# A change to a kernel

A Trainium2 kernel in Tile. Each change is traced through the code before it is run; then its result is given, and at the end why.

## The inputs

From the reference program:

~~~python
D_MODEL = 1024
BATCH = 1
SEQ = 256
DEPTH = 2
HEAD_DIM = 64
D_MIX = D_MODEL
GROUP_W = D_MIX // 4
N_HEADS_A = GROUP_W // HEAD_DIM
N_HEADS_B = GROUP_W // HEAD_DIM
N_GROUPS_C = 4
N_GROUPS_D = 4
MOBA_BLOCK = 256
MOBA_TOPK = 3
QBLOCK = 128
ROPE_THETA = 500000.0
ROPE_DIM = HEAD_DIM // 4
SGU_CHUNK = 128
POOL_WINDOWS = (2, 4, 8, 16)
D_FF = 2816
CONV_WIDTH = 3
DN_ALPHA = (2 * DEPTH) ** 0.25
DN_BETA = (8 * DEPTH) ** -0.25
LN_EPS = 1e-5
IN_SIZES = (GROUP_W, GROUP_W, GROUP_W, GROUP_W, GROUP_W, GROUP_W, N_HEADS_B, GROUP_W, GROUP_W, GROUP_W)
IN_SPLITS = tuple(int(s) for s in np.cumsum(IN_SIZES)[:-1])
N_IN = int(sum(IN_SIZES))
kernel_name = "hybrid_moba_fox_sgu_pool_block"
_drawn_inputs = setup_inputs
def setup_inputs(seed: int = 0) -> dict:
    key = jax.random.key(seed)
    ks = jax.random.split(key, 20)
    L = DEPTH
    nrm = jax.random.normal
    f32 = jnp.float32
    ch = GROUP_W // N_GROUPS_D
    return {
        'x': nrm(ks[0], (BATCH, SEQ, D_MODEL), f32),
        'w_in': nrm(ks[1], (L, D_MODEL, N_IN), f32) * D_MODEL ** -0.5,
        'b_forget': 3.0 + 0.1 * nrm(ks[2], (L, N_HEADS_B), f32),
        'sgu_ln_g': 1.0 + 0.05 * nrm(ks[3], (L, GROUP_W), f32),
        'sgu_ln_b': 0.02 * nrm(ks[4], (L, GROUP_W), f32),
        'sgu_w': nrm(ks[5], (L, N_GROUPS_C, SGU_CHUNK, SGU_CHUNK), f32) * SGU_CHUNK ** -0.5,
        'sgu_b': 1.0 + 0.1 * nrm(ks[6], (L, N_GROUPS_C, SGU_CHUNK), f32),
        'pool_w': nrm(ks[7], (L, N_GROUPS_D, ch, ch), f32) * ch ** -0.5,
        'pool_scale': 1.0 + 0.1 * nrm(ks[8], (L, GROUP_W), f32),
        'w_o': nrm(ks[9], (L, D_MIX, D_MODEL), f32) * D_MIX ** -0.5 * DN_BETA,
        'ln1_g': 1.0 + 0.05 * nrm(ks[10], (L, D_MODEL), f32),
        'ln1_b': 0.02 * nrm(ks[11], (L, D_MODEL), f32),
        'w_up': nrm(ks[12], (L, D_MODEL, 2 * D_FF), f32) * D_MODEL ** -0.5,
        'conv_w': nrm(ks[13], (L, CONV_WIDTH, 2 * D_FF), f32) * CONV_WIDTH ** -0.5,
        'conv_b': 0.02 * nrm(ks[14], (L, 2 * D_FF), f32),
        'w_down': nrm(ks[15], (L, D_FF, D_MODEL), f32) * D_FF ** -0.5 * DN_BETA,
        'ln2_g': 1.0 + 0.05 * nrm(ks[16], (L, D_MODEL), f32),
        'ln2_b': 0.02 * nrm(ks[17], (L, D_MODEL), f32),
    }
def setup_inputs(seed=0):
    import zlib
    import numpy as np
    out = dict(_drawn_inputs(seed))
    spreads = {}
    factors = {'b_forget': 64.0,
     'sgu_ln_g': 8.0,
     'sgu_ln_b': 33.377,
     'sgu_b': 3.328,
     'pool_scale': 2.709,
     'conv_b': 6.606}
    for name, (base, spread) in spreads.items():
        noise = np.random.default_rng([zlib.crc32(name.encode()), seed]).standard_normal(out[name].shape)
        drawn = base * np.exp(spread * noise) if base else spread * noise
        out[name] = __import__('jax').numpy.asarray(drawn.astype(out[name].dtype))
    for name, factor in factors.items():
        out[name] = (out[name] * factor).astype(out[name].dtype)
    return out
~~~

## The kernel

This version passes the check below.

~~~python
import math
from contextlib import ExitStack
import concourse.bass as bass
import concourse.tile as tile
from concourse import mybir
from concourse._compat import with_exitstack
F32 = mybir.dt.float32
F32R = mybir.dt.float32r
AF = mybir.ActivationFunctionType
ALU = mybir.AluOpType
AX = mybir.AxisListType
P = 128
S = 256
DM = 1024
DEPTH = 2
NKT = DM // P
DFF = 2816
NPAIR = DFF // P
HD = 64
ALPHA = (2 * DEPTH) ** 0.25
LN_EPS = 1e-5
MASK = -(2.0**100)
RAWS = 5
UNITS = 9
AHEAD = 4
NTOK = 3
NSKEW_DN = 6
WU = 1040
W2 = 7
YB = 8
O_ORDER = (4, 5, 2, 3, 6, 7, 0, 1)
DOWN_AFTER = {j: (j - 1,) for j in range(6, NPAIR)}
DOWN_AFTER.update({3: (0,), 4: (1, 2), 5: (3, 4), NPAIR: (NPAIR - 1,)})
CW_COS, CW_SIN, CW_ID, CW_TRI, CW_MASK, CW_INV = 0, 512, 1024, 1152, 1408, 1536
CW = 2048
@with_exitstack
def hybrid_block(ctx, tc, x, xT, wA1, wA2, wA3, wZ, wO, wU, wD, lnp, vecs, sguwT, colp, convp, poolw, consts, out):
    nc = tc.nc
    ctx.enter_context(nc.allow_low_precision("float32r parts of an exact split"))
    cpool = ctx.enter_context(tc.tile_pool(name="cpool", bufs=1))
    wpool = ctx.enter_context(tc.tile_pool(name="wpool", bufs=2))
    apool = ctx.enter_context(tc.tile_pool(name="apool", bufs=2))
    ppool = ctx.enter_context(tc.tile_pool(name="ppool", bufs=8, space=bass.MemoryType.PSUM))
    def psum():
        return ppool.tile([P, 512], F32, tag="ps", name="ps")
    cst = cpool.tile([P, CW], F32, name="cst")
    cos2 = cst[:, CW_COS:CW_COS + 512]
    sin2 = cst[:, CW_SIN:CW_SIN + 512]
    ident = cst[:, CW_ID:CW_ID + P]
    tri = cst[:, CW_TRI:CW_TRI + 256]
    inv = cst[:, CW_INV:CW_INV + 512].rearrange("p (g t) -> p g t", g=2)
    ident_r = cpool.tile([P, P], F32R, name="ident_r")
    mask_r = cpool.tile([P, P], F32R, name="mask_r")
    tri_r = cpool.tile([P, 256], F32R, name="tri_r")
    neghalf = cpool.tile([P, 4], F32, name="neghalf")
    stream = []
    index = {}
    def plan(key, src, width):
        index[key] = len(stream)
        stream.append((src, width))
    for l in range(DEPTH):
        for i in range(4):
            plan((l, "A1", i), wA1[l, i], 1024)
        for i in range(2):
            plan((l, "A2", i), wA2[l, i], 1040)
        for i in range(2):
            plan((l, "A3", i), wA3[l, i], 1024)
        for i in range(10):
            plan((l, "Z", i), wZ[l, i], 1024)
        for i, kt in enumerate(O_ORDER):
            plan((l, "O", kt), wO[l, kt], 1024)
        for j in range(NPAIR + 4):
            if j < NPAIR:
                for c in range(2):
                    plan((l, "U", j, c), wU[l, j, c], 1024)
            for kt in DOWN_AFTER.get(j, ()):
                plan((l, "D", kt), wD[l, kt], 1024)
    units = {}
    loaded = {}
    done = {"dma": 0, "split": 0}
    def load_one(pieces=1):
        i = done["dma"]
        src, width = stream[i]
        raw = wpool.tile([P, WU], F32, tag="raw", name="raw", bufs=RAWS)
        n = width // pieces
        for p in range(pieces):
            nc.sync.dma_start(raw[:, p * n:(p + 1) * n], src[:, p * n:(p + 1) * n])
        loaded[i] = raw
        done["dma"] += 1
    def split_one(pieces=1):
        i = done["split"]
        width = stream[i][1]
        while done["dma"] <= i:
            load_one(pieces)
        raw = loaded.pop(i)
        h = wpool.tile([P, WU], F32R, tag="wh", name="wh", bufs=UNITS)
        lo = wpool.tile([P, WU], F32R, tag="wl", name="wl", bufs=UNITS)
        n = width // pieces
        for p in range(pieces):
            ps = slice(p * n, (p + 1) * n)
            nc.scalar.copy(h[:, ps], raw[:, ps])
            nc.vector.tensor_sub(lo[:, ps], raw[:, ps], h[:, ps].bitcast(F32))
        units[i] = (h, lo)
        done["split"] += 1
        while done["dma"] < min(done["split"] + RAWS, len(stream)):
            load_one()
    def weights(key, ahead=AHEAD):
        i = index[key]
        while done["split"] <= min(i + ahead, len(stream) - 1):
            split_one()
        return units[i]
    xTh = cpool.tile([P, NKT, S], F32R, name="xTh")
    xTl = cpool.tile([P, NKT, S], F32R, name="xTl")
    x_sb = [None, None]
    def load_x():
        for m in range(2):
            x_sb[m] = apool.tile([P, DM], F32, tag=f"x{m}", name=f"x{m}", bufs=1)
            nc.sync.dma_start(x_sb[m], x[m * P:(m + 1) * P, :])
    for g, kn in enumerate((1, 1, 2, 4)):
        k0 = (0, 1, 2, 4)[g]
        ks = slice(k0, k0 + kn)
        xt = wpool.tile([P, WU], F32, tag="raw", name="xt", bufs=RAWS)
        xv = xt[:, :kn * S].rearrange("p (k t) -> p k t", k=kn)
        nc.sync.dma_start(xv, xT[:, ks, :])
        if g == 0:
            load_one(2)
        nc.scalar.copy(xTh[:, ks, :], xv)
        nc.vector.tensor_sub(xTl[:, ks, :], xv, xTh[:, ks, :].bitcast(F32))
        if g == 1:
            split_one(2)
        elif g > 1:
            split_one()
    nc.gpsimd.memset(neghalf, -0.5)
    nc.sync.dma_start(cst, consts)
    weights((0, "A1", 3), 0)
    nc.vector.tensor_copy(ident_r, ident)
    nc.vector.tensor_copy(mask_r, cst[:, CW_MASK:CW_MASK + P])
    nc.vector.tensor_copy(tri_r, tri)
    def bcast_rows(src, n):
        return bass.AP(tensor=src.tensor, offset=src.offset, ap=[[0, P], [1, n]])
    lay = {}
    def load_layer(l):
        d = {}
        d["vec"] = apool.tile([P, 516], F32, tag="vec", name="vec", bufs=1)
        nc.sync.dma_start(d["vec"], bcast_rows(vecs[l], 516))
        d["col"] = apool.tile([P, 6], F32, tag="col", name="col")
        nc.sync.dma_start(d["col"], colp[l])
        d["sw"] = apool.tile([P, 4, P], F32, tag="sw", name="sw", bufs=1)
        nc.sync.dma_start(d["sw"], sguwT[l])
        nc.gpsimd.affine_select(out=d["sw"], in_=d["sw"], pattern=[[0, 4], [1, P]], compare_op=ALU.is_ge,
                                fill=0.0, base=0, channel_multiplier=-1)
        d["pw"] = apool.tile([P, 2, P], F32, tag="pw", name="pw", bufs=1)
        nc.sync.dma_start(d["pw"], poolw[l])
        lay[l] = d
    def load_conv(l):
        cv = apool.tile([P, 4, 2 * NPAIR], F32, tag="conv", name="conv", bufs=1)
        nc.sync.dma_start(cv, convp[l])
        lay[l]["conv"] = cv
    def load_ln(l, which):
        t = apool.tile([P, 2, DM], F32, tag="lnp", name="lnp", bufs=1)
        row = lnp[l, which]
        nc.sync.dma_start(t, bass.AP(tensor=row.tensor, offset=row.offset, ap=[[0, P], [DM, 2], [1, DM]]))
        return t
    def layer_norm(m, acc, ln, final):
        r = apool.tile([P, DM], F32, tag="r", name="r", bufs=1)
        st = apool.tile([P, 2, 6], F32, tag="lnst", name="lnst")
        for n in range(2):
            ns = slice(512 * n, 512 * n + 512)
            nc.vector.scalar_tensor_tensor(r[:, ns], x_sb[m][:, ns], ALPHA, acc[n], op0=ALU.mult, op1=ALU.add)
            nc.vector.bn_stats(st[:, n, :], r[:, ns])
        mv = apool.tile([P, 4], F32, tag="mv", name="mv")
        nc.vector.bn_aggr(mv[:, 0:2], st.rearrange("p a b -> p (a b)"))
        nc.gpsimd.tensor_scalar(mv[:, 2:3], mv[:, 1:2], LN_EPS, None, op0=ALU.add)
        nc.gpsimd.tensor_tensor(mv[:, 3:4], mv[:, 2:3], neghalf[:, 0:1], op=ALU.pow)
        xn = apool.tile([P, DM], F32, tag=f"x{m}", name=f"x{m}", bufs=1)
        for n in range(2):
            ns = slice(512 * n, 512 * n + 512)
            nc.vector.scalar_tensor_tensor(r[:, ns], r[:, ns], mv[:, 0:1], ln[:, 0, ns],
                                           op0=ALU.subtract, op1=ALU.mult)
        for n in range(2):
            ns = slice(512 * n, 512 * n + 512)
            nc.vector.scalar_tensor_tensor(xn[:, ns], r[:, ns], mv[:, 3:4], ln[:, 1, ns],
                                           op0=ALU.mult, op1=ALU.add)
            if final:
                nc.sync.dma_start(out[m * P:(m + 1) * P, ns], xn[:, ns])
        x_sb[m] = xn
        def turn(n):
            tp = psum()
            for k in range(4):
                nc.tensor.transpose(tp[:, k * P:(k + 1) * P], xn[:, 512 * n + k * P:512 * n + (k + 1) * P], ident)
            tv = tp.rearrange("p (k t) -> p k t", k=4)
            ks, ms = slice(4 * n, 4 * n + 4), slice(m * P, (m + 1) * P)
            nc.scalar.copy(xTh[:, ks, ms], tv)
            nc.vector.tensor_sub(xTl[:, ks, ms], tv, xTh[:, ks, ms].bitcast(F32))
        return turn
    def y_transposed(ysb, yh, yl):
        tp = psum()
        for m in range(2):
            nc.tensor.transpose(tp[:, m * P:(m + 1) * P], ysb[:, m, :], ident)
        nc.scalar.copy(yh, tp[:, :S])
        nc.vector.tensor_sub(yl, tp[:, :S], yh.bitcast(F32))
    def mixer(l, norm2):
        d = lay[l]
        vec = d["vec"]
        yT = {}
        for kt in range(NKT):
            yh = apool.tile([P, S], F32R, tag="yh", name="yh", bufs=YB)
            yl = apool.tile([P, S], F32R, tag="yl", name="yl", bufs=YB)
            yT[kt] = (yh, yl)
        V, U, VN = [], [], []
        zf = apool.tile([P, 2, 4], F32, tag="zf", name="zf")
        tok = {}
        def tokens(key, m):
            wd, nk = {"A1": (512, 2), "A2": (260, 4), "A3": (256, 4)}[key]
            ms = slice(m * P, (m + 1) * P)
            acc = psum()
            for k in range(NKT):
                h, lo = weights((l, key, k // nk))
                o = (k % nk) * wd
                wh, wl = h[:, o:o + wd], lo[:, o:o + wd]
                a = acc[:, :wd]
                nc.tensor.matmul(a, xTh[:, k, ms], wh, start=(k == 0), stop=False)
                nc.tensor.matmul(a, xTh[:, k, ms], wl, start=False, stop=False)
                nc.tensor.matmul(a, xTl[:, k, ms], wh, start=False, stop=(k == NKT - 1))
            if key == "A1":
                v = apool.tile([P, 512], F32, tag=f"v{m}", name="v", bufs=1)
                nc.scalar.copy(v, acc)
                V.append(v)
            elif key == "A2":
                u = apool.tile([P, S], F32, tag="u", name="u")
                nc.scalar.activation(u, acc[:, :256], AF.Gelu)
                nc.vector.tensor_add(zf[:, m, :], acc[:, 256:260], vec[:, 512:516])
                U.append(u)
            else:
                gv = apool.tile([P, 4, HD], F32, tag="gv", name="gv")
                nc.scalar.activation(gv.rearrange("p g c -> p (g c)"), acc[:, :256], AF.Gelu)
                st = apool.tile([P, 4, 6], F32, tag="sst", name="sst")
                mv = apool.tile([P, 4, 2], F32, tag="smv", name="smv")
                rs = apool.tile([P, 2, 4], F32, tag="srs", name="srs")
                for g in range(4):
                    nc.vector.bn_stats(st[:, g, :], gv[:, g, :])
                for g in range(4):
                    nc.vector.bn_aggr(mv[:, g, :], st[:, g, :])
                nc.gpsimd.tensor_scalar(rs[:, 0, :], mv[:, :, 1], LN_EPS, None, op0=ALU.add)
                nc.gpsimd.tensor_tensor(rs[:, 1, :], rs[:, 0, :], neghalf, op=ALU.pow)
                for g in range(4):
                    nc.vector.tensor_scalar(gv[:, g, :], gv[:, g, :], mv[:, g, 0:1], rs[:, 1, g:g + 1],
                                            op0=ALU.subtract, op1=ALU.mult)
                gf = gv.rearrange("p g c -> p (g c)")
                nc.gpsimd.tensor_mul(gf, gf, vec[:, 0:256])
                nc.gpsimd.tensor_add(gf, gf, vec[:, 256:512])
                VN.append(gv)
        order = (("A1", 0), ("A1", 1), ("A2", 0), ("A2", 1), ("A3", 0), ("A3", 1))
        if norm2 is not None:
            order = (("A1", 0), ("A2", 0), ("A1", 1), ("A2", 1), ("A3", 0), ("A3", 1))
        for i, (key, m) in enumerate(order):
            tokens(key, m)
            if i == 0 and norm2 is not None:
                turn1 = norm2()
            if i == 1 and norm2 is not None:
                turn1(0)
                turn1(1)
        if norm2 is None:
            load_x()
        zz = zf.rearrange("p m h -> p (m h)")
        nz = apool.tile([P, 8], F32, tag="nz", name="nz")
        w = apool.tile([P, 8], F32, tag="w", name="w")
        t1 = apool.tile([P, 8], F32, tag="t1", name="t1")
        s1 = apool.tile([P, 8], F32, tag="s1", name="s1")
        s2 = apool.tile([P, 8], F32, tag="s2", name="s2")
        pl = apool.tile([P, 8], F32, tag="pl", name="pl")
        nlog = apool.tile([P, 2, 4], F32, tag="nlog", name="nlog")
        nlf = nlog.rearrange("p m h -> p (m h)")
        nh = apool.tile([P, 2, 4], F32R, tag="nh", name="nh")
        nl = apool.tile([P, 2, 4], F32R, tag="nl", name="nl")
        cq = apool.tile([P, 2, 4], F32, tag="cq", name="cq")
        def forget_gates():
            nc.vector.scalar_tensor_tensor(nz, zz, -1.0, zz, op0=ALU.mult, op1=ALU.min)
            nc.scalar.activation(w, nz, AF.Exp)
            nc.vector.tensor_scalar(t1, w, 2.0, None, op0=ALU.add)
            nc.vector.reciprocal(t1, t1)
            nc.vector.tensor_mul(s1, w, t1)
            nc.vector.tensor_mul(s2, s1, s1)
            nc.vector.tensor_scalar(pl, s2, 1.0 / 15, None, op0=ALU.mult)
            for c in (13, 11, 9, 7, 5, 3):
                nc.vector.scalar_tensor_tensor(pl, pl, 1.0 / c, s2, op0=ALU.add, op1=ALU.mult)
            nc.vector.scalar_tensor_tensor(pl, pl, 1.0, s1, op0=ALU.add, op1=ALU.mult)
            nc.vector.tensor_scalar(t1, zz, 0.0, None, op0=ALU.min)
            nc.vector.scalar_tensor_tensor(nlf, pl, 2.0, t1, op0=ALU.mult, op1=ALU.subtract)
            nc.vector.tensor_copy(nh, nlog)
            nc.vector.tensor_sub(nl, nlog, nh.bitcast(F32))
        def cumulate():
            cps = psum()
            nc.tensor.matmul(cps[:, 0:4], tri[:, 0:P], nlog[:, 0, :], start=True, stop=True)
            nc.tensor.matmul(cps[:, 4:8], tri[:, P:2 * P], nlog[:, 0, :], start=True, stop=False)
            nc.tensor.matmul(cps[:, 4:8], tri[:, 0:P], nlog[:, 1, :], start=False, stop=True)
            nc.vector.tensor_scalar(cq.rearrange("p m h -> p (m h)"), cps[:, 0:8], -1.0, None, op0=ALU.mult)
        yc = [apool.tile([P, 2, P], F32, tag="yc", name="yc") for _ in range(2)]
        def gating():
            for m in range(2):
                ps = psum()
                for g in range(4):
                    gs = slice(g * HD, (g + 1) * HD)
                    nc.tensor.matmul(ps[:, gs], d["sw"][:, g, :], VN[m][:, g, :], start=True, stop=True)
                for g in range(4):
                    gs = slice(g * HD, (g + 1) * HD)
                    nc.vector.scalar_tensor_tensor(yc[g // 2][:, m, (g % 2) * HD:(g % 2 + 1) * HD], ps[:, gs],
                                                   d["col"][:, g:g + 1], U[m][:, gs], op0=ALU.add, op1=ALU.mult)
        def gating_out():
            for kt in range(2):
                y_transposed(yc[kt], *yT[4 + kt])
        zacc = {}
        def feature(i, c):
            if c == 0:
                zacc[i] = psum()
            h, lo = weights((l, "Z", 2 * i + c))
            a = zacc[i][:, c * S:(c + 1) * S]
            for k in range(NKT):
                wh, wl = h[:, k * P:(k + 1) * P], lo[:, k * P:(k + 1) * P]
                nc.tensor.matmul(a, wh, xTh[:, k, :], start=(k == 0), stop=False)
                nc.tensor.matmul(a, wh, xTl[:, k, :], start=False, stop=False)
                nc.tensor.matmul(a, wl, xTh[:, k, :], start=False, stop=(k == NKT - 1))
        att = {}
        def rotary(i, z_i):
            acc = zacc[z_i]
            z = apool.tile([P, 512], F32, tag="w2", name="zrot", bufs=W2)
            nc.scalar.copy(z, acc)
            sw = apool.tile([P, 512], F32, tag="w2", name="swp", bufs=W2)
            nc.vector.stream_shuffle(sw, z, [(q + 8) % 16 if q < 16 else q for q in range(32)])
            nc.gpsimd.tensor_mul(sw, sw, sin2)
            qk = apool.tile([P, 2, S], F32, tag="w2", name="qk", bufs=W2)
            qf = qk.rearrange("p a t -> p (a t)")
            nc.vector.tensor_mul(qf, acc, cos2)
            nc.vector.tensor_add(qf, qf, sw)
            att[0, i] = {"qk": qk}
        def forget(i, z_i):
            acc = zacc[z_i]
            qk = apool.tile([P, 2, S], F32, tag="w2", name="qk", bufs=W2)
            nc.scalar.mul(qk[:, 0, :], acc[:, :S], HD ** -0.5)
            nc.scalar.copy(qk[:, 1, :], acc[:, S:])
            att[1, i] = {"qk": qk}
        def scores(mx, i):
            t = att[mx, i]
            qk = t["qk"]
            nm = apool.tile([P, 2, 2], F32, tag="nm", name="nm")
            sm = t["sm"] = apool.tile([P, 2, 2], F32, tag="sm", name="sm")
            sc = []
            for hh in range(2):
                rows = slice(hh * HD, (hh + 1) * HD)
                ps = psum()
                sc.append(ps)
                for m in range(2):
                    o, n = (0, P) if m == 0 else (P, 2 * P)
                    a, dg = ps[:, o:o + n], ps[:, o + n - P:o + n]
                    nc.tensor.matmul(a, qk[rows, 0, m * P:(m + 1) * P], qk[rows, 1, 0:n], start=True, stop=False)
                    if mx == 1:
                        for part in (nh, nl):
                            hd = 2 * i + hh
                            nc.tensor.matmul(a, part[:, 0, hd:hd + 1].to_broadcast([P, P]), tri_r[:, 0:n],
                                             start=False, stop=False)
                            if m == 1:
                                nc.tensor.matmul(dg, part[:, 1, hd:hd + 1].to_broadcast([P, P]), tri_r[:, 0:P],
                                                 start=False, stop=False)
                    nc.tensor.matmul(dg, ident_r, mask_r, start=False, stop=True)
                for m in range(2):
                    o, n = (0, P) if m == 0 else (P, 2 * P)
                    nc.vector.reduce_max(nm[:, m, hh:hh + 1], ps[:, o:o + n], axis=AX.X, negate=True)
            if mx == 1:
                cqv = cq[:, :, 2 * i:2 * i + 2]
                nm2 = apool.tile([P, 2, 2], F32, tag="nm2", name="nm2")
                nc.vector.tensor_sub(nm2, nm, cqv)
                nc.vector.tensor_add(nm2, nm2, cqv)
                nm = nm2
            t["pr"] = []
            for hh in range(2):
                pr = apool.tile([P, 384], F32, tag="pr", name="pr", bufs=3)
                for m in range(2):
                    o, n = (0, P) if m == 0 else (P, 2 * P)
                    nc.scalar.activation(pr[:, o:o + n], sc[hh][:, o:o + n], AF.Exp, bias=nm[:, m, hh:hh + 1],
                                         scale=1.0, accum_out=sm[:, m, hh:hh + 1])
                t["pr"].append(pr)
        def turned(mx, i):
            t = att[mx, i]
            t["pt"] = []
            for hh in range(2):
                tp = psum()
                for b in range(3):
                    nc.tensor.transpose(tp[:, b * P:(b + 1) * P], t["pr"][hh][:, b * P:(b + 1) * P], ident)
                pt = apool.tile([P, 384], F32, tag="pt", name="pt")
                nc.scalar.copy(pt, tp[:, :384])
                t["pt"].append(pt)
        def values(mx, i):
            t = att[mx, i]
            yps = psum()
            for hh in range(2):
                pt = t["pt"][hh]
                vs = slice(256 * mx + HD * (2 * i + hh), 256 * mx + HD * (2 * i + hh + 1))
                y0 = yps[:, hh * HD:(hh + 1) * HD]
                y1 = yps[:, P + hh * HD:P + (hh + 1) * HD]
                nc.tensor.matmul(y0, pt[:, 0:P], V[0][:, vs], start=True, stop=True)
                nc.tensor.matmul(y1, pt[:, P:2 * P], V[0][:, vs], start=True, stop=False)
                nc.tensor.matmul(y1, pt[:, 2 * P:3 * P], V[1][:, vs], start=False, stop=True)
            ri = apool.tile([P, 4], F32, tag="ri", name="ri")
            nc.vector.reciprocal(ri, t["sm"].rearrange("p m h -> p (m h)"))
            ysb = t["y"] = apool.tile([P, 2, P], F32, tag="ysb", name="ysb")
            nc.vector.tensor_tensor(ysb.rearrange("p m (h c) -> p (m h) c", h=2),
                                    yps[:, :256].rearrange("p (a c) -> p a c", c=HD),
                                    ri[:, :, None].to_broadcast([P, 4, HD]), op=ALU.mult)
        def attended(mx, i):
            y_transposed(att[mx, i]["y"], *yT[2 * mx + i])
        pool = {}
        def pooling(z_i):
            acc = zacc[z_i]
            W = 16 + S
            pp = apool.tile([P, 2, W], F32, tag="w2", name="pp", bufs=W2)
            nc.gpsimd.memset(pp[:, :, 0:16], 0.0)
            nc.scalar.copy(pp[:, :, 16:], acc.rearrange("p (a t) -> p a t", a=2))
            a2 = apool.tile([P, 2, W], F32, tag="w2", name="a2", bufs=W2)
            a4 = apool.tile([P, 2, W], F32, tag="w2", name="a4", bufs=W2)
            a8 = apool.tile([P, 2, W], F32, tag="w2", name="a8", bufs=W2)
            a16 = a8[:, 1, :]
            a8 = a8[:, 0, :]
            nc.gpsimd.tensor_add(a2[:, :, 1:], pp[:, :, 1:], pp[:, :, :W - 1])
            nc.gpsimd.tensor_add(a4[:, :, 3:], a2[:, :, 3:], a2[:, :, 1:W - 2])
            nc.gpsimd.tensor_add(a8[:, 7:], a4[:, 1, 7:], a4[:, 1, 3:W - 4])
            nc.gpsimd.tensor_add(a16[:, 16:], a8[:, 16:], a8[:, 8:W - 8])
            po = pool["po"] = apool.tile([P, 2, S], F32, tag="w2", name="po", bufs=W2)
            lo, hi = slice(0, HD), slice(HD, P)
            nc.gpsimd.tensor_mul(po[lo, 0, :], a2[lo, 0, 16:], inv[lo, 0, :])
            nc.gpsimd.tensor_mul(po[hi, 0, :], a4[hi, 0, 16:], inv[hi, 0, :])
            nc.gpsimd.tensor_mul(po[lo, 1, :], a8[lo, 16:], inv[lo, 1, :])
            nc.gpsimd.tensor_mul(po[hi, 1, :], a16[hi, 16:], inv[hi, 1, :])
            nc.gpsimd.tensor_sub(po, po, pp[:, :, 16:])
        def pool_out():
            ps = psum()
            for g in range(2):
                nc.tensor.matmul(ps[:, g * S:(g + 1) * S], d["pw"][:, g, :], pool["po"][:, g, :], start=True, stop=True)
            for g in range(2):
                yd = apool.tile([P, S], F32, tag="yd", name="yd", bufs=1)
                nc.vector.tensor_scalar(yd, ps[:, g * S:(g + 1) * S], d["col"][:, 4 + g:5 + g], None, op0=ALU.mult)
                yh, yl = yT[6 + g]
                nc.scalar.copy(yh, yd)
                nc.vector.tensor_sub(yl, yd, yh.bitcast(F32))
        oacc = {}
        def project(kt, ms):
            h, lo = weights((l, "O", kt))
            yh, yl = yT[kt]
            for m in ms:
                for n in range(2):
                    if (m, n) not in oacc:
                        oacc[m, n] = psum()
                first, last = kt == O_ORDER[0], kt == O_ORDER[-1]
                sl = slice(m * P, (m + 1) * P)
                for n in range(2):
                    ns = slice(512 * n, 512 * n + 512)
                    nc.tensor.matmul(oacc[m, n], yh[:, sl], h[:, ns], start=first, stop=False)
                    nc.tensor.matmul(oacc[m, n], yh[:, sl], lo[:, ns], start=False, stop=False)
                    nc.tensor.matmul(oacc[m, n], yl[:, sl], h[:, ns], start=False, stop=last)
        both = (0, 1)
        feature(0, 0)
        forget_gates()
        feature(0, 1)
        pooling(0)
        feature(1, 0)
        cumulate()
        feature(1, 1)
        forget(0, 1)
        gating()
        feature(2, 0)
        scores(1, 0)
        gating_out()
        feature(2, 1)
        forget(1, 2)
        turned(1, 0)
        feature(3, 0)
        values(1, 0)
        scores(1, 1)
        feature(3, 1)
        rotary(0, 3)
        attended(1, 0)
        turned(1, 1)
        feature(4, 0)
        values(1, 1)
        scores(0, 0)
        feature(4, 1)
        rotary(1, 4)
        attended(1, 1)
        turned(0, 0)
        pool_out()
        project(4, both)
        values(0, 0)
        project(5, both)
        attended(0, 0)
        scores(0, 1)
        project(2, both)
        turned(0, 1)
        project(3, both)
        values(0, 1)
        for kt in (6, 7):
            project(kt, (0,))
        attended(0, 1)
        for kt in (0, 1):
            project(kt, (0,))
        load_conv(l)
        ln = load_ln(l, 0)
        turn0 = layer_norm(0, [oacc[0, 0], oacc[0, 1]], ln, False)
        for i, kt in enumerate((6, 7, 0, 1)):
            project(kt, (1,))
            if i >= 2:
                turn0(i - 2)
        return lambda: layer_norm(1, [oacc[1, 0], oacc[1, 1]], ln, False)
    def ffn(l, norm1):
        cv = lay[l]["conv"]
        acc = {}
        pss, toks, gs = {}, {}, {}
        def up_tokens(j, m):
            ps = psum()
            ms = slice(m * P, (m + 1) * P)
            for k in range(NKT):
                h, lo = weights((l, "U", j, k // 4))
                wh, wl = h[:, (k % 4) * S:(k % 4 + 1) * S], lo[:, (k % 4) * S:(k % 4 + 1) * S]
                a = ps[:, :S]
                nc.tensor.matmul(a, xTh[:, k, ms], wh, start=(k == 0), stop=False)
                nc.tensor.matmul(a, xTh[:, k, ms], wl, start=False, stop=False)
                nc.tensor.matmul(a, xTl[:, k, ms], wh, start=False, stop=(k == NKT - 1))
            t = apool.tile([P, S], F32, tag="tk", name="tk", bufs=NTOK + 1)
            nc.scalar.copy(t, ps[:, :S])
            toks[j, m] = t
        def turn(j):
            ps = pss[j] = psum()
            for c in range(2):
                for m in range(2):
                    nc.tensor.transpose(ps[:, c * S + m * P:c * S + (m + 1) * P], toks[j, m][:, c * P:(c + 1) * P], ident)
        def up(j):
            ps = pss[j] = psum()
            for c in range(2):
                h, lo = weights((l, "U", j, c))
                a = ps[:, c * S:(c + 1) * S]
                for k in range(NKT):
                    wh, wl = h[:, k * P:(k + 1) * P], lo[:, k * P:(k + 1) * P]
                    nc.tensor.matmul(a, wh, xTh[:, k, :], start=(k == 0), stop=False)
                    nc.tensor.matmul(a, wh, xTl[:, k, :], start=False, stop=False)
                    nc.tensor.matmul(a, wl, xTh[:, k, :], start=False, stop=(k == NKT - 1))
        def gate(j):
            ps = pss[j]
            t = []
            for c in range(2):
                ch = j + c * NPAIR
                a = apool.tile([P, S], F32, tag=f"cv{c}", name="cva")
                z = ps[:, c * S:(c + 1) * S]
                nc.scalar.activation(a, z, AF.Identity, bias=cv[:, 3, ch:ch + 1], scale=cv[:, 2, ch:ch + 1])
                nc.vector.scalar_tensor_tensor(a[:, 1:], z[:, :S - 1], cv[:, 1, ch:ch + 1], a[:, 1:],
                                               op0=ALU.mult, op1=ALU.add)
                nc.vector.scalar_tensor_tensor(a[:, 2:], z[:, :S - 2], cv[:, 0, ch:ch + 1], a[:, 2:],
                                               op0=ALU.mult, op1=ALU.add)
                t.append(a)
            nc.scalar.activation(t[0], t[0], AF.Silu)
            nc.vector.tensor_mul(t[1], t[0], t[1])
            gh = apool.tile([P, S], F32R, tag="yh", name="gh", bufs=YB)
            gl = apool.tile([P, S], F32R, tag="yl", name="gl", bufs=YB)
            nc.scalar.copy(gh, t[1])
            nc.vector.tensor_sub(gl, t[1], gh.bitcast(F32))
            gs[j] = gh, gl
        def down(j, m):
            h, lo = weights((l, "D", j))
            ms = slice(m * P, (m + 1) * P)
            gh, gl = gs[j]
            for n in range(2):
                if (m, n) not in acc:
                    acc[m, n] = psum()
            for n in range(2):
                ns = slice(512 * n, 512 * n + 512)
                nc.tensor.matmul(acc[m, n], gh[:, ms], h[:, ns], start=(j == 0), stop=False)
                nc.tensor.matmul(acc[m, n], gh[:, ms], lo[:, ns], start=False, stop=False)
                nc.tensor.matmul(acc[m, n], gl[:, ms], h[:, ns], start=False, stop=(j == NPAIR - 1))
        for j in range(NTOK):
            up_tokens(j, 0)
            if j == 0:
                turn1 = norm1()
                ln = load_ln(l, 1)
            if j == NTOK - 1:
                turn1(0)
                turn1(1)
        for j in range(NTOK):
            up_tokens(j, 1)
            if j >= 1:
                turn(j - 1)
                gate(j - 1)
        late = []
        for j in range(NTOK, NPAIR):
            up(j)
            if j == NTOK:
                turn(NTOK - 1)
                gate(NTOK - 1)
            gate(j)
            for kt in DOWN_AFTER.get(j, ()):
                down(kt, 0)
                if kt < NPAIR - NSKEW_DN:
                    down(kt, 1)
                else:
                    late.append(kt)
        if l + 1 < DEPTH:
            load_layer(l + 1)
        for kt in late[:2]:
            down(kt, 1)
        last = NPAIR - 1
        down(last, 0)
        turn0 = layer_norm(0, [acc[0, 0], acc[0, 1]], ln, l == DEPTH - 1)
        rest = late[2:] + [last]
        for i, kt in enumerate(rest):
            down(kt, 1)
            if l + 1 < DEPTH and i >= len(rest) - 2:
                turn0(i - len(rest) + 2)
        return lambda: layer_norm(1, [acc[1, 0], acc[1, 1]], ln, l == DEPTH - 1)
    load_layer(0)
    norm2 = None
    for l in range(DEPTH):
        norm1 = mixer(l, norm2)
        norm2 = ffn(l, norm1)
    norm2()
def _constants(np):
    c = np.zeros((P, CW), np.float32)
    pos = np.arange(S, dtype=np.float64)
    half = HD // 8
    freq = 500000.0 ** (-np.arange(0, 2 * half, 2, dtype=np.float64) / (2 * half))
    ang = (pos[None, :].astype(np.float32) * freq[:, None].astype(np.float32)).astype(np.float64)
    cos, sin = np.ones((HD, S)), np.zeros((HD, S))
    cos[:half] = cos[half:2 * half] = np.cos(ang)
    sin[:half], sin[half:2 * half] = -np.sin(ang), np.sin(ang)
    for h in range(2):
        rows = slice(h * HD, (h + 1) * HD)
        c[rows, CW_COS:CW_COS + S], c[rows, CW_COS + S:CW_COS + 2 * S] = cos / 8, cos
        c[rows, CW_SIN:CW_SIN + S], c[rows, CW_SIN + S:CW_SIN + 2 * S] = sin / 8, sin
    c[:, CW_ID:CW_ID + P] = np.eye(P)
    i = np.arange(P)
    c[:, CW_TRI:CW_TRI + P] = i[:, None] <= i[None, :]
    c[:, CW_TRI + P:CW_TRI + 2 * P] = 1.0
    c[:, CW_MASK:CW_MASK + P] = np.where(i[None, :] <= i[:, None], 0.0, MASK)
    for g, win in enumerate((2, 4, 8, 16)):
        cnt = np.minimum(np.arange(S) + 1, win)
        o = CW_INV + (g // 2) * S
        c[(g % 2) * HD:(g % 2 + 1) * HD, o:o + S] = 1.0 / cnt
    return c
def _layout(np, a):
    L = DEPTH
    f = {k: np.asarray(v) for k, v in a.items()}
    w = f["w_in"].reshape(L, NKT, P, -1).transpose(0, 2, 1, 3)
    aq, ak, av, bq, bk, bv, bf, cu, cv, dp = np.split(w, list(np.cumsum([256] * 6 + [4] + [256] * 2)), axis=3)
    c = np.ascontiguousarray
    g1 = np.concatenate([av, bv], 3).reshape(L, P, 4, 2 * 512).transpose(0, 2, 1, 3)
    up = f["w_up"].reshape(L, NKT, P, 2, NPAIR, P)
    wU = up.transpose(0, 4, 3, 2, 1, 5).reshape(L, NPAIR, 2, P, -1).copy()
    tok = up[:, :, :, :, :NTOK].reshape(L, 2, 4, P, 2, NTOK, P)
    wU[:, :NTOK] = tok.transpose(0, 5, 1, 3, 2, 4, 6).reshape(L, NTOK, 2, P, -1)
    d = {
        "x": f["x"].reshape(S, DM),
        "xT": f["x"].reshape(S, NKT, P).transpose(2, 1, 0),
        "wA1": g1,
        "wA2": np.concatenate([cu, bf], 3).reshape(L, P, 2, 4 * 260).transpose(0, 2, 1, 3),
        "wA3": cv.reshape(L, P, 2, 4 * 256).transpose(0, 2, 1, 3),
        "wZ": np.stack([t[..., i * P:(i + 1) * P].reshape(L, P, -1) for t, i in (
            (dp, 0), (dp, 1), (bq, 0), (bk, 0), (bq, 1), (bk, 1), (aq, 0), (ak, 0), (aq, 1), (ak, 1))], 1),
        "wO": f["w_o"].reshape(L, NKT, P, DM),
        "wU": wU,
        "wD": f["w_down"].reshape(L, NPAIR, P, DM),
        "lnp": np.stack([f["ln1_g"], f["ln1_b"], f["ln2_g"], f["ln2_b"]], 1).reshape(L, 2, 2, DM),
        "vecs": np.concatenate([f["sgu_ln_g"], f["sgu_ln_b"], f["b_forget"]], 1),
        "sguwT": f["sgu_w"].transpose(0, 3, 1, 2),
        "colp": np.concatenate([f["sgu_b"].transpose(0, 2, 1), f["pool_scale"].reshape(L, 2, P).transpose(0, 2, 1)], 2),
        "convp": np.concatenate([f["conv_w"], f["conv_b"][:, None]], 1).reshape(L, 4, 2 * NPAIR, P).transpose(0, 3, 1, 2),
    }
    pw = np.zeros((L, P, 2, P), np.float32)
    for g in range(4):
        r = slice((g % 2) * HD, (g % 2 + 1) * HD)
        pw[:, r, g // 2, r] = f["pool_w"][:, g]
    d["poolw"] = pw
    d["consts"] = _constants(np)
    return {k: c(v) for k, v in d.items()}
def kernel(**inputs):
    import numpy as _np
    import concourse.bacc as _bacc
    import concourse.tile as _tile
    from concourse.bass_utils import run_bass_kernel_spmd as _run
    nc = _bacc.Bacc("TRN2", target_bir_lowering=False, num_devices=1)
    arrays, args = {}, []
    for name, a in _layout(_np, inputs).items():
        arrays[f"in_{name}_dram"] = a
        args.append(nc.dram_tensor(f"in_{name}_dram", a.shape, F32, kind="ExternalInput").ap())
    args.append(nc.dram_tensor("out_0_dram", (S, DM), F32, kind="ExternalOutput").ap())
    with _tile.TileContext(nc) as tc:
        hybrid_block(tc, *args)
    r = _run(nc, [arrays], core_ids=[0])
    return r.results[0]["out_0_dram"].reshape(1, S, DM)
~~~

## The check

Each version is built for the chip and then run in the instruction-level simulator with its race detector on. The run must end, and the outputs must be finite and agree with the reference within bounds. A version can fail by a data race, a semaphore race, a deadlock, NaN or inf, wrong values, a read of memory that it has not written, or a refusal by the build. The simulator fills memory that was never written with NaN and refuses most reads of bytes that still belong to an earlier tile. Tile gives a tile its slot at its first write; tiles of one tag take their slots in the order in which the code first writes them, while other ready work may be reordered; a deadlock over slots is found when the kernel is built.

## Change 1, to the kernel above

~~~diff
--- before.py
+++ after.py
@@ -1,5 +1,5 @@
 import math
-from contextlib import ExitStack
+from contextlib import ExitStack, nullcontext
 import concourse.bass as bass
 import concourse.tile as tile
 from concourse import mybir
@@ -20,19 +20,20 @@
 ALPHA = (2 * DEPTH) ** 0.25
 LN_EPS = 1e-5
 MASK = -(2.0**100)
-RAWS = 5
-UNITS = 9
-AHEAD = 4
+RAWS = 4
+UNITS = 10
+AHEAD = 5
 NTOK = 3
 NSKEW_DN = 6
 WU = 1040
 W2 = 7
 YB = 8
 O_ORDER = (4, 5, 2, 3, 6, 7, 0, 1)
-DOWN_AFTER = {j: (j - 1,) for j in range(6, NPAIR)}
-DOWN_AFTER.update({3: (0,), 4: (1, 2), 5: (3, 4), NPAIR: (NPAIR - 1,)})
-CW_COS, CW_SIN, CW_ID, CW_TRI, CW_MASK, CW_INV = 0, 512, 1024, 1152, 1408, 1536
+DOWN_AFTER = {j: (j - 1,) for j in range(6, NPAIR - 2)}
+DOWN_AFTER.update({3: (0,), 4: (1, 2), 5: (3, 4), NPAIR - 2: (), NPAIR - 1: (NPAIR - 3, NPAIR - 2), NPAIR: (NPAIR - 1,)})
+CW_COS, CW_SIN, CW_INV, CW_ID, CW_TRI, CW_MASK = 0, 512, 1024, 1536, 1664, 1920
 CW = 2048
+CW_KEPT = CW_TRI
 @with_exitstack
 def hybrid_block(ctx, tc, x, xT, wA1, wA2, wA3, wZ, wO, wU, wD, lnp, vecs, sguwT, colp, convp, poolw, consts, out):
     nc = tc.nc
@@ -43,11 +44,10 @@
     ppool = ctx.enter_context(tc.tile_pool(name="ppool", bufs=8, space=bass.MemoryType.PSUM))
     def psum():
         return ppool.tile([P, 512], F32, tag="ps", name="ps")
-    cst = cpool.tile([P, CW], F32, name="cst")
+    cst = cpool.tile([P, CW_KEPT], F32, name="cst")
     cos2 = cst[:, CW_COS:CW_COS + 512]
     sin2 = cst[:, CW_SIN:CW_SIN + 512]
     ident = cst[:, CW_ID:CW_ID + P]
-    tri = cst[:, CW_TRI:CW_TRI + 256]
     inv = cst[:, CW_INV:CW_INV + 512].rearrange("p (g t) -> p g t", g=2)
     ident_r = cpool.tile([P, P], F32R, name="ident_r")
     mask_r = cpool.tile([P, P], F32R, name="mask_r")
@@ -78,6 +78,10 @@
     units = {}
     loaded = {}
     done = {"dma": 0, "split": 0}
+    depth = [1]
+    behind = [None]
+    def fence():
+        return tc.issue_after(behind[0].ins) if behind[0] is not None else nullcontext()
     def load_one(pieces=1):
         i = done["dma"]
         src, width = stream[i]
@@ -99,10 +103,11 @@
         for p in range(pieces):
             ps = slice(p * n, (p + 1) * n)
             nc.scalar.copy(h[:, ps], raw[:, ps])
-            nc.vector.tensor_sub(lo[:, ps], raw[:, ps], h[:, ps].bitcast(F32))
+            with fence():
+                nc.vector.tensor_sub(lo[:, ps], raw[:, ps], h[:, ps].bitcast(F32))
         units[i] = (h, lo)
         done["split"] += 1
-        while done["dma"] < min(done["split"] + RAWS, len(stream)):
+        while done["dma"] < min(done["split"] + depth[0], len(stream)):
             load_one()
     def weights(key, ahead=AHEAD):
         i = index[key]
@@ -116,26 +121,33 @@
         for m in range(2):
             x_sb[m] = apool.tile([P, DM], F32, tag=f"x{m}", name=f"x{m}", bufs=1)
             nc.sync.dma_start(x_sb[m], x[m * P:(m + 1) * P, :])
-    for g, kn in enumerate((1, 1, 2, 4)):
-        k0 = (0, 1, 2, 4)[g]
+    def load_xT(k0, kn):
         ks = slice(k0, k0 + kn)
-        xt = wpool.tile([P, WU], F32, tag="raw", name="xt", bufs=RAWS)
-        xv = xt[:, :kn * S].rearrange("p (k t) -> p k t", k=kn)
+        xt = apool.tile([P, 2, S], F32, tag="w2", name="xt", bufs=W2)
+        xv = xt[:, :kn, :]
         nc.sync.dma_start(xv, xT[:, ks, :])
-        if g == 0:
-            load_one(2)
+        return ks, xv
+    def split_xT(ks, xv):
         nc.scalar.copy(xTh[:, ks, :], xv)
         nc.vector.tensor_sub(xTl[:, ks, :], xv, xTh[:, ks, :].bitcast(F32))
-        if g == 1:
-            split_one(2)
-        elif g > 1:
+    first = load_xT(0, 1)
+    load_one(2)
+    split_xT(*first)
+    split_one(2)
+    for k0, kn in ((1, 1), (2, 2), (4, 2), (6, 2)):
+        split_xT(*load_xT(k0, kn))
+        if k0 >= 2:
             split_one()
     nc.gpsimd.memset(neghalf, -0.5)
-    nc.sync.dma_start(cst, consts)
     weights((0, "A1", 3), 0)
-    nc.vector.tensor_copy(ident_r, ident)
-    nc.vector.tensor_copy(mask_r, cst[:, CW_MASK:CW_MASK + P])
-    nc.vector.tensor_copy(tri_r, tri)
+    depth[0] = RAWS
+    nc.sync.dma_start(cst, consts[:, :CW_KEPT])
+    once = apool.tile([P, 384], F32, tag="w2", name="once", bufs=W2)
+    nc.sync.dma_start(once, consts[:, CW_KEPT:])
+    nc.scalar.copy(ident_r, ident)
+    nc.scalar.copy(tri_r, once[:, :256])
+    nc.scalar.copy(mask_r, once[:, 256:])
+    tri = tri_r.bitcast(F32)
     def bcast_rows(src, n):
         return bass.AP(tensor=src.tensor, offset=src.offset, ap=[[0, P], [1, n]])
     lay = {}
@@ -162,32 +174,30 @@
         nc.sync.dma_start(t, bass.AP(tensor=row.tensor, offset=row.offset, ap=[[0, P], [DM, 2], [1, DM]]))
         return t
     def layer_norm(m, acc, ln, final):
-        r = apool.tile([P, DM], F32, tag="r", name="r", bufs=1)
+        r = x_sb[m]
         st = apool.tile([P, 2, 6], F32, tag="lnst", name="lnst")
         for n in range(2):
             ns = slice(512 * n, 512 * n + 512)
-            nc.vector.scalar_tensor_tensor(r[:, ns], x_sb[m][:, ns], ALPHA, acc[n], op0=ALU.mult, op1=ALU.add)
+            nc.vector.scalar_tensor_tensor(r[:, ns], r[:, ns], ALPHA, acc[n], op0=ALU.mult, op1=ALU.add)
             nc.vector.bn_stats(st[:, n, :], r[:, ns])
         mv = apool.tile([P, 4], F32, tag="mv", name="mv")
         nc.vector.bn_aggr(mv[:, 0:2], st.rearrange("p a b -> p (a b)"))
         nc.gpsimd.tensor_scalar(mv[:, 2:3], mv[:, 1:2], LN_EPS, None, op0=ALU.add)
         nc.gpsimd.tensor_tensor(mv[:, 3:4], mv[:, 2:3], neghalf[:, 0:1], op=ALU.pow)
-        xn = apool.tile([P, DM], F32, tag=f"x{m}", name=f"x{m}", bufs=1)
         for n in range(2):
             ns = slice(512 * n, 512 * n + 512)
             nc.vector.scalar_tensor_tensor(r[:, ns], r[:, ns], mv[:, 0:1], ln[:, 0, ns],
                                            op0=ALU.subtract, op1=ALU.mult)
         for n in range(2):
             ns = slice(512 * n, 512 * n + 512)
-            nc.vector.scalar_tensor_tensor(xn[:, ns], r[:, ns], mv[:, 3:4], ln[:, 1, ns],
-                                           op0=ALU.mult, op1=ALU.add)
+            behind[0] = nc.vector.scalar_tensor_tensor(r[:, ns], r[:, ns], mv[:, 3:4], ln[:, 1, ns],
+                                                       op0=ALU.mult, op1=ALU.add)
             if final:
-                nc.sync.dma_start(out[m * P:(m + 1) * P, ns], xn[:, ns])
-        x_sb[m] = xn
+                nc.sync.dma_start(out[m * P:(m + 1) * P, ns], r[:, ns])
         def turn(n):
             tp = psum()
             for k in range(4):
-                nc.tensor.transpose(tp[:, k * P:(k + 1) * P], xn[:, 512 * n + k * P:512 * n + (k + 1) * P], ident)
+                nc.tensor.transpose(tp[:, k * P:(k + 1) * P], r[:, 512 * n + k * P:512 * n + (k + 1) * P], ident)
             tv = tp.rearrange("p (k t) -> p k t", k=4)
             ks, ms = slice(4 * n, 4 * n + 4), slice(m * P, (m + 1) * P)
             nc.scalar.copy(xTh[:, ks, ms], tv)
@@ -210,18 +220,21 @@
         V, U, VN = [], [], []
         zf = apool.tile([P, 2, 4], F32, tag="zf", name="zf")
         tok = {}
-        def tokens(key, m):
+        def tokens(key, ms):
             wd, nk = {"A1": (512, 2), "A2": (260, 4), "A3": (256, 4)}[key]
-            ms = slice(m * P, (m + 1) * P)
-            acc = psum()
+            accs = {m: psum() for m in ms}
             for k in range(NKT):
                 h, lo = weights((l, key, k // nk))
                 o = (k % nk) * wd
                 wh, wl = h[:, o:o + wd], lo[:, o:o + wd]
-                a = acc[:, :wd]
-                nc.tensor.matmul(a, xTh[:, k, ms], wh, start=(k == 0), stop=False)
-                nc.tensor.matmul(a, xTh[:, k, ms], wl, start=False, stop=False)
-                nc.tensor.matmul(a, xTl[:, k, ms], wh, start=False, stop=(k == NKT - 1))
+                for m in ms:
+                    a, t = accs[m][:, :wd], slice(m * P, (m + 1) * P)
+                    nc.tensor.matmul(a, xTh[:, k, t], wh, start=(k == 0), stop=False)
+                    nc.tensor.matmul(a, xTh[:, k, t], wl, start=False, stop=False)
+                    nc.tensor.matmul(a, xTl[:, k, t], wh, start=False, stop=(k == NKT - 1))
+            for m in ms:
+                token_results(key, m, accs[m])
+        def token_results(key, m, acc):
             if key == "A1":
                 v = apool.tile([P, 512], F32, tag=f"v{m}", name="v", bufs=1)
                 nc.scalar.copy(v, acc)
@@ -250,16 +263,19 @@
                 nc.gpsimd.tensor_mul(gf, gf, vec[:, 0:256])
                 nc.gpsimd.tensor_add(gf, gf, vec[:, 256:512])
                 VN.append(gv)
-        order = (("A1", 0), ("A1", 1), ("A2", 0), ("A2", 1), ("A3", 0), ("A3", 1))
-        if norm2 is not None:
-            order = (("A1", 0), ("A2", 0), ("A1", 1), ("A2", 1), ("A3", 0), ("A3", 1))
-        for i, (key, m) in enumerate(order):
-            tokens(key, m)
-            if i == 0 and norm2 is not None:
-                turn1 = norm2()
-            if i == 1 and norm2 is not None:
-                turn1(0)
-                turn1(1)
+        if norm2 is None:
+            for key in ("A1", "A2", "A3"):
+                tokens(key, (0, 1))
+        else:
+            tokens("A1", (0,))
+            turn1 = norm2()
+            tokens("A2", (0,))
+            turn1(0)
+            turn1(1)
+            tokens("A1", (1,))
+            tokens("A2", (1,))
+            tokens("A3", (0,))
+            tokens("A3", (1,))
         if norm2 is None:
             load_x()
         zz = zf.rearrange("p m h -> p (m h)")
@@ -462,9 +478,9 @@
         feature(0, 1)
         pooling(0)
         feature(1, 0)
-        cumulate()
         feature(1, 1)
         forget(0, 1)
+        cumulate()
         gating()
         feature(2, 0)
         scores(1, 0)
@@ -688,6 +704,7 @@
         args.append(nc.dram_tensor(f"in_{name}_dram", a.shape, F32, kind="ExternalInput").ap())
     args.append(nc.dram_tensor("out_0_dram", (S, DM), F32, kind="ExternalOutput").ap())
     with _tile.TileContext(nc) as tc:
-        hybrid_block(tc, *args)
+        with tc.manual_schedule(engines={mybir.EngineType.PE}):
+            hybrid_block(tc, *args)
     r = _run(nc, [arrays], core_ids=[0])
     return r.results[0]["out_0_dram"].reshape(1, S, DM)
~~~

### Trace

1. Hunks in order.
- Import of `nullcontext`. Constants: RAWS 5→4, UNITS 9→10, AHEAD 4→5. `DOWN_AFTER` loses D19 at j=20 and gives j=21 both 19 and 20. The constant columns are permuted.
- `cst` shrinks to 1664 columns; `tri` moves.
- `depth`, `behind` and `fence` are added; the lo subtraction is fenced; prefetch depth is variable.
- The start-up xT tiles move from tag "raw" to tag "w2"; a tile `once` holds tri and mask.
- `layer_norm` works in place in `x_sb[m]`.
- `tokens` takes a tuple of m; `token_results` is split off.
- `cumulate()` moves after `forget(0, 1)`.
- PE is put under `manual_schedule`.

2. Constants. The offsets are 0, 512, 1024, 1536, 1664, 1920, and 1920+128=2048. `CW_KEPT` = 1664 keeps cos, sin, inv and ident. `once` is 384 wide, from `consts[:, 1664:]`: 256 of tri, then 128 of mask. `_constants` fills by name, so the host follows. `tri = tri_r.bitcast(F32)` replaces the slice of `cst`; tri holds only 0 and 1, which no rounding to F32R alters. `tri_r` is written by `nc.scalar.copy(tri_r, once[:, :256])` before the first `cumulate`. Nothing reads `cst` past column 1663.

3. Space. One more unit pair adds 2·4160=8320 bytes. One raw less gives back 4160, `cst` 1536, and the vanished `r` tile 4096. The total falls by 1472 bytes, and the w2 slots keep their maximum of 544 words since xt is 512 and `once` is 384.

4. Start-up trips. `load_one(2)` makes dma=1. `split_one(2)` splits 0, and with depth 1 loads until dma=2. Chunks (1,1), (2,2), (4,2), (6,2) cover k 1 to 7, and the last three each split one unit: split=4, dma=5. `weights((0,"A1",3),0)` then splits nothing. The depth becomes 4. At most two raws are alive before that and four after, within RAWS. Five xt and `once` take six of seven w2 slots, the xt freed by ACT and DVE reads and `once` by ACT reads, none of which needs PE work. All eight k of xTh and xTl are written before the tokens.

5. New `DOWN_AFTER`. Loop j=3 does D0, j=4 D1 and D2, j=5 D3 and D4, j=6 D5, j=19 D18, j=20 nothing, j=21 D19 and D20; D21 follows the loop. `late` = 16..20, since 16 = NPAIR−6. Then `down(16,1)`, `down(17,1)`, `down(21,0)`, `layer_norm(0)`, and `rest` = 18, 19, 20, 21. Every kt gets both m once, start at j==0 and stop at 21 last. `gs[19]` and `gs[20]` are made by gates 19 and 20 before j=21's downs. Live gh: 16 to 21 is six of eight. The stream plan uses the same dictionary, so first uses stay in index order.

6. Can units deadlock with PE held in program order? Take d as D16: U18 d+1,2; D17 d+3; U19 d+4,5; D18 d+6; U20 d+7,8; U21 d+9,10; D19 d+11; D20 d+12; D21 d+13; next A1 from d+14. At `down(20,0)` the splits run to d+17. Not yet released are D16 to D20, D21 and four A1 units: ten, exactly UNITS. `down(21,0)` asks for d+18 after D16 and D17 finished. No stall there.

7. Layer 1 tokens. With a as A1's first unit, `tokens("A2",(0,))` reaches a+5 and splits to a+10: a..a+10 is eleven units against ten slots. Unit a+10 must wait for a, whose last reader is `tokens("A1",(1,))` at k=1, which PE issues later. Does that matmul depend on a+10? It needs unit a (split long ago), and xTh for m=1 from `turn1`, whose transposes precede it on PE and whose copy and subtraction have no fence and touch no unit. The A2 matmuls before it need only a+4 and a+5. So a is released, and a+10 follows, provided ACT and DVE work around the waiting split, which the stated reordering of other ready work gives; only PE is put under the manual schedule. A3 then asks for a+11 and a+12, whose slots A1's second pass frees.

8. The FFN has the same form. `up_tokens(2,0)` uses u5 and splits to u10: u0..u10, eleven. u10 waits for u0, freed by `up_tokens(0,1)`, which needs `turn1` and, of the units, u0 and u1 only. At the end of the mixer, `project(1,(0,))` splits from o+7 to o+12 while o+4 to o+7 are still pinned: nine live. Raw slots fill in the same index order, so a stalled split holds back only later raws.

9. Fence. `behind[0]` is the last scale-and-shift of a norm already traced, and the edges go from later lo subtractions to it. Does that norm depend on a later-traced split? Its `acc[n]` comes from matmuls earlier in code with units already split: `project(1,(0,))` for the first, all `project(kt,(1,))` for `norm1`, down(21,·) for the others. Its `ln` is loaded earlier. All edges run backward in code, and being on one engine need no semaphore. Splits in layer 0's mixer before the first norm get `nullcontext`. Whether the returned object carries `.ins` is not printed elsewhere; nothing shown speaks against it.

10. PE order against other slots. tk has four slots: `up_tokens(1,1)` needs a fifth tile, but only its ACT copy waits; its matmuls need a bank, and `turn(0)` behind it on PE reads tiles already copied. pr has three: scores(1,1) needs two after turned(1,0) freed two. PSUM: the most long-lived banks are four `oacc` or `acc`, with two for scores and one or two for transposes; every other reader depends on earlier PE work. In layer 0 the token pairs use two banks a key, released by ACT and DVE.

11. `tokens` with both m interleaves matmuls of separate banks, so one `start` does not clear the other's bits; the Trainium skill's PSUM page confines that clearing to the bank and quadrants written. In `cumulate` the groups run one after another, and nlog is ready since `forget_gates` comes earlier. `cq` is written before `scores(1, 0)` reads it. Z order is unaffected.

12. In-place norm. The first pass reads `r[:, ns]` and overwrites the same elements, aligned exactly; bn_stats reads the sum; the two later passes also write where they read. The old x is not needed after the sum. The VectorE page warns of partially overlapping operands; here overlap is exact, and these are two-tensor ops, which have no two-port mode. `turn` reads `r`, and the next norm's write waits for those transposes through Tile's tracking. `load_x` fills both tiles before the first norm. The final DMA reads `r[:, ns]` after its write.

13. Legality: ACT copies SBUF fp32 to F32R, as the splits do; no GpSimd operand is in PSUM. `nc.tensor.matmul` takes fp32 `tri` against fp32 `nlog`.

14. Weighing: no fault was followed to an end. The riskiest new access is the write of the eleventh unit (a+10, u10) into a slot still read by a second token pass; it closes because `tokens("A1", (1,))` and `up_tokens(0,1)` need no later unit. What remains open is the builder's treatment of `manual_schedule`. The forecast is a pass.

Verdict before the run: it passes the check (chance of passing: 86 in 100).

### Result

The version passed the check.

## Why change 1 passed

A near version deadlocked:

~~~text
DeadlockException: Deadlock detected!
Tile xt_103 (needed by I-104, InstDMACopy from kernel.py::124) is waiting for a slot of tag 'raw' of pool 'wpool' (bufs=5); all of that tag's slots are held by raw_101, raw_93, raw_95, raw_97, raw_99.
Tile lnp_1284 (needed by I-1285, InstDMACopy from kernel.py::162) is waiting for a slot of tag 'lnp' (without tag= or offset=, a tile's tag is its name) of pool 'apool' (bufs=1); all of that tag's slots are held by lnp_1175.
Tile vec_3293 (needed by I-3294, InstDMACopy from kernel.py::145) is waiting for a slot of tag 'vec' (without tag= or offset=, a tile's tag is its name) of pool 'apool' (bufs=1); all of that tag's slots are held by vec_134.
[cut]
~~~

From that version to this one (the hunks that bear on the fault; 9 others are left out):

~~~diff
--- before.py
+++ after.py
@@ -21,7 +21,7 @@
 LN_EPS = 1e-5
 MASK = -(2.0**100)
-RAWS = 5
-UNITS = 9
-AHEAD = 2
+RAWS = 4
+UNITS = 10
+AHEAD = 5
 NTOK = 3
 NSKEW_DN = 6
@@ -79,4 +79,8 @@
     loaded = {}
     done = {"dma": 0, "split": 0}
+    depth = [1]
+    behind = [None]
+    def fence():
+        return tc.issue_after(behind[0].ins) if behind[0] is not None else nullcontext()
     def load_one(pieces=1):
         i = done["dma"]
@@ -100,8 +104,9 @@
             ps = slice(p * n, (p + 1) * n)
             nc.scalar.copy(h[:, ps], raw[:, ps])
-            nc.vector.tensor_sub(lo[:, ps], raw[:, ps], h[:, ps].bitcast(F32))
+            with fence():
+                nc.vector.tensor_sub(lo[:, ps], raw[:, ps], h[:, ps].bitcast(F32))
         units[i] = (h, lo)
         done["split"] += 1
-        while done["dma"] < min(done["split"] + RAWS, len(stream)):
+        while done["dma"] < min(done["split"] + depth[0], len(stream)):
             load_one()
     def weights(key, ahead=AHEAD):
@@ -117,24 +122,31 @@
             x_sb[m] = apool.tile([P, DM], F32, tag=f"x{m}", name=f"x{m}", bufs=1)
             nc.sync.dma_start(x_sb[m], x[m * P:(m + 1) * P, :])
-    for g, kn in enumerate((1, 1, 2, 4)):
-        k0 = (0, 1, 2, 4)[g]
+    def load_xT(k0, kn):
         ks = slice(k0, k0 + kn)
-        xt = wpool.tile([P, WU], F32, tag="raw", name="xt", bufs=RAWS)
-        xv = xt[:, :kn * S].rearrange("p (k t) -> p k t", k=kn)
+        xt = apool.tile([P, 2, S], F32, tag="w2", name="xt", bufs=W2)
+        xv = xt[:, :kn, :]
         nc.sync.dma_start(xv, xT[:, ks, :])
-        if g == 0:
-            load_one(2)
+        return ks, xv
+    def split_xT(ks, xv):
         nc.scalar.copy(xTh[:, ks, :], xv)
         nc.vector.tensor_sub(xTl[:, ks, :], xv, xTh[:, ks, :].bitcast(F32))
-        if g == 1:
-            split_one(2)
-        elif g > 1:
+    first = load_xT(0, 1)
+    load_one(2)
+    split_xT(*first)
+    split_one(2)
+    for k0, kn in ((1, 1), (2, 2), (4, 2), (6, 2)):
+        split_xT(*load_xT(k0, kn))
+        if k0 >= 2:
             split_one()
     nc.gpsimd.memset(neghalf, -0.5)
-    nc.sync.dma_start(cst, consts)
     weights((0, "A1", 3), 0)
-    nc.vector.tensor_copy(ident_r, ident)
-    nc.vector.tensor_copy(mask_r, cst[:, CW_MASK:CW_MASK + P])
-    nc.vector.tensor_copy(tri_r, tri)
+    depth[0] = RAWS
+    nc.sync.dma_start(cst, consts[:, :CW_KEPT])
+    once = apool.tile([P, 384], F32, tag="w2", name="once", bufs=W2)
+    nc.sync.dma_start(once, consts[:, CW_KEPT:])
+    nc.scalar.copy(ident_r, ident)
+    nc.scalar.copy(tri_r, once[:, :256])
+    nc.scalar.copy(mask_r, once[:, 256:])
+    tri = tri_r.bitcast(F32)
     def bcast_rows(src, n):
         return bass.AP(tensor=src.tensor, offset=src.offset, ap=[[0, P], [1, n]])
@@ -689,5 +705,5 @@
     args.append(nc.dram_tensor("out_0_dram", (S, DM), F32, kind="ExternalOutput").ap())
     with _tile.TileContext(nc) as tc:
-        with tc.manual_schedule(engines={mybir.EngineType.DVE}):
+        with tc.manual_schedule(engines={mybir.EngineType.PE}):
             hybrid_block(tc, *args)
     r = _run(nc, [arrays], core_ids=[0])
~~~

The start-up prefetch is where slots could most easily have locked. In the near version, `split_one(2)` at `g == 1` splits unit 0 and loads on to `done["split"] + RAWS` = 6. Five raws, units 1 to 5, then fill all five `raw` slots. The message names them: raw_101, raw_93, raw_95, raw_97, raw_99. The next chunk's `xt` carries the same tag, so xt_103 waits.

The slot it needs comes free only after a later `tensor_sub(lo…)`. The near version puts DVE under `manual_schedule`, and there chunk 2's `xTl` subtraction, which reads xt_103, comes earlier. That closes a cycle, and it follows from the code and the message. The passing kernel has the same `raw` lines with no `manual_schedule`, so DVE could run unit 1's split first. The lnp and vec waits are likely downstream.

The new version takes `xt` from tag `w2`, where five chunks and `once` use six of seven slots. It holds `depth = [1]` through start-up and orders only PE. Each breaks this cycle by the code; none was run alone.

The later risk is eleven units against `UNITS` = 10. The eleventh split waits for a release by `tokens("A1", (1,))` or `up_tokens(0, 1)`, neither of which needs it.

On a chip. No chip run of this version is shown, and a pass in the simulator leaves that open.

The trace in hindsight. Step 4 decided it: it counts the start-up raws under `depth` and the six `w2` slots, which is where the near version locked. Steps 6 to 8 recount correctly: ten units at `down(20,0)`, eleven at layer 1's A2 and at `up_tokens(2,0)`, nine at `project(1,(0,))`.



Step 7 rests on the stated reordering of other ready work. Step 9 left open whether the returned instruction has `.ins`, and step 14 left open how `manual_schedule` is treated. The pass settles both for the build and the simulator.

To carry over. When an engine is put under `manual_schedule`, check every pooled tag for a tile whose slot is freed only by a later instruction of that same engine. Count prefetched tiles of a shared tag against its `bufs` before the first release.
